# A change to a kernel

A Trainium2 kernel in raw Bass. Each change is traced through the code before it is run; then its result is given, and at the end why.

## The inputs

From the reference program:

~~~python
D_MODEL = 1024
BATCH = 1
SEQ = 512
DEPTH = 1
GRID_W = 64
CTX_LEN = 256
SSD_EXPAND = 2
D_INNER = SSD_EXPAND * D_MODEL
SSD_HEADDIM = 64
SSD_HEADS = D_INNER // SSD_HEADDIM
SSD_GROUPS = 4
SSD_STATE = 128
SSD_CONV = 5
SSD_CHUNK = 128
D_BC = SSD_GROUPS * SSD_STATE
D_XBC = D_INNER + 2 * D_BC
POOL_WINDOWS = (2, 4, 8, 16)
POOL_WIDTH = D_MODEL
POOL_GROUPS = len(POOL_WINDOWS)
POOL_GROUP_DIM = POOL_WIDTH // POOL_GROUPS
IN_SPLITS = (D_INNER, D_INNER + D_XBC, D_INNER + D_XBC + 2 * SSD_HEADS,
             D_INNER + D_XBC + 2 * SSD_HEADS + POOL_WIDTH)
IN_COLS = IN_SPLITS[-1] + 2 * D_MODEL
MOE_GROUPS = 4
MOE_EXPERTS_PER_GROUP = 8
MOE_EXPERTS = MOE_GROUPS * MOE_EXPERTS_PER_GROUP
MOE_TOP_K = 2
D_EXPERT = 512
MOE_BLOCK = 256
DEEPNORM_ALPHA = (2.0 * DEPTH) ** 0.25
DEEPNORM_BETA = (8.0 * DEPTH) ** -0.25
NORM_EPS = 1e-5
HEAD_DIM = 64
ATTN_HEADS = 8
ATTN_WIDTH = ATTN_HEADS * HEAD_DIM
ROPE_DIM = HEAD_DIM // 4
ROPE_THETA = 500000.0
HG_HEADS = 4
def setup_inputs(seed=0):
    out = dict(first_inputs(seed))
    for name, value in second_inputs(seed + 1).items():
        if name != "x":
            out[name + "_2"] = value
    return out
def setup_inputs(seed=0):
    import zlib
    import numpy as np
    out = dict(_drawn_inputs(seed))
    spreads = {}
    factors = {'ctx': 3.192,
     'conv_b': 4.468,
     'd_skip': 3.529,
     'b_router_group': 4.961,
     'b_router_expert': 6.749,
     'ffn1_norm_2': 5.463,
     'mix_norm_2': 3.493,
     'q_norm_2': 8.0,
     'k_norm_2': 8.0,
     'hg_out_norm_2': 7.486,
     'ffn2_norm_2': 7.761}
    for name, (base, spread) in spreads.items():
        noise = np.random.default_rng([zlib.crc32(name.encode()), seed]).standard_normal(out[name].shape)
        drawn = base * np.exp(spread * noise) if base else spread * noise
        out[name] = __import__('jax').numpy.asarray(drawn.astype(out[name].dtype))
    for name, factor in factors.items():
        out[name] = (out[name] * factor).astype(out[name].dtype)
    return out
~~~

## The kernel

This version passes the check below. Parts that the changes do not touch are left out, as marked.

~~~python
from contextlib import ExitStack
import numpy as np
import concourse.bass as bass
from concourse import mybir
F32 = mybir.dt.float32
FR = mybir.dt.float32r
I32 = mybir.dt.int32
U32 = mybir.dt.uint32
ALU = mybir.AluOpType
ACT = mybir.ActivationFunctionType
AX = mybir.AxisListType
ALPHA = 2.0 ** 0.25
# ... lines 13 to 16 left out
NPAIR = 4
NBLK = 32 + NOV
NRAW = 4
NMORE = 5
NHL = 5
WORDS = 53200
AHEAD = 4
# ... lines 24 to 61 left out
class Signal:
    def __init__(self, sem, counted, step=1):
        self.sem, self.counted, self.step = sem, counted, step
        self.n, self.at = 0, {}
    def next(self, key=None):
        self.n += self.step
        if key is not None:
            self.at[key] = self.n
        return self.sem, self.step
    def mark(self, key):
        self.at[key] = self.n
    def when(self, key):
        return self.sem, self.counted.get(key, 1)
    def now(self):
        return self.sem, self.n
class Engine:
    def __init__(self, e):
        self.e, self.passed = e, {}
    def wait_ge(self, sem, value):
        if value > self.passed.get(sem.name, 0):
            self.e.wait_ge(sem, value)
            self.passed[sem.name] = value
class Banks:
    def __init__(self, banks, counted):
        self.banks, self.counted = banks, counted
        self.free = [(i, None, None) for i in range(len(banks))]
        self.of = {}
    def take(self, pe, key):
        i, signal, done = self.free.pop(0)
        if signal is not None:
            pe.wait_ge(*signal.when(done))
        self.of[key] = i
        return self.banks[i]
    def give(self, key, signal, done):
        self.free.append((self.of[key], signal, done))
    def __getitem__(self, key):
        return self.banks[self.counted.get(key, 0)]
# ... lines 99 to 114 left out
class Plan:
    def __init__(self, events):
        self.keys = [(key, kind) for what, key, kind in events if what == "take"]
        self.slot, self.before, self.half, self.half_before = [], [], [], []
# ... lines 119 to 121 left out
        self.split, self.at = 0, 0
        kinds = [what for what, _k, _r in events]
        held = kinds.index("hold") if "hold" in kinds else len(kinds)
# ... lines 125 to 127 left out
        for e, (what, key, _kind) in enumerate(events):
# ... lines 129 to 150 left out
            else:
                self.raw_free = [x for x in self.raw_free if x[0] < NRAW]
                self.slots_now = NRAW
# ... lines 154 to 156 left out
    def advance(self):
# ... lines 158 to 161 left out
        while self.split < min(len(self.slot), self.at + AHEAD):
# ... lines 163 to 168 left out
                if self.slot[n] < self.slots_now:
                    self.raw_free.append((self.slot[n], n))
            self.half.append(half)
# ... lines 172 to 178 stand in the diff
        for n in range(6 * len(small)):
# ... lines 180 to 193 stand in the diff
            n = len(self.order)
            self.tile_of[(j, name, a)] = n
            if not self.small[j]:
                self.first[n] = len(self.part_of)
                self.part_of += [(n, 0), (n, 1)]
            self.order.append((j, name, a))
        self.group[(kind, j)] = len(self.ends)
# ... lines 201 to 206 stand in the diff
    def free(self, sp, n):
        if n in self.first:
            sp.wait_ge(*self.w_lo.when(self.first[n] + 1))
        elif n >= 0:
            sp.wait_ge(*self.pe_out.when(("tile", n)))
    def load(self, sp, end=None):
        while self.loaded < (len(self.order) if end is None else end):
            n = self.loaded
            self.free(sp, self.before[n])
            source = self.source(*self.order[n])
            k = source.shape[1]
            self.nc.sync.dma_start(self.raw(n).rearrange("p (k n) -> p k n", k=k), source).then_inc(
                *self.loads[self.at[n]].next(n))
            self.loaded += 1
    def part(self, h):
        n, p = self.part_of[h]
        i = h % NHL
        return self.halves[:, i, 0, :], self.halves[:, i, 1, :], self.raw(n)[:, 1024 * p:1024 * p + 1024], n
    def hi(self, act, end):
        while self.hi_made < end:
            h = self.hi_made
            hi, _lo, raw, n = self.part(h)
            act.wait_ge(*self.loads[self.at[n]].when(n))
            if h >= NHL:
                act.wait_ge(*self.pe_out.when(("part", h - NHL)))
            self.nc.scalar.activation(hi, raw, ACT.Copy).then_inc(*self.w_hi.next(h))
            self.hi_made += 1
    def lo(self, dve, end):
        while self.lo_made < end:
            h = self.lo_made
            hi, lo, raw, _n = self.part(h)
            dve.wait_ge(*self.w_hi.when(h))
            self.nc.vector.tensor_tensor(lo, raw, hi.bitcast(F32), ALU.subtract).then_inc(*self.w_lo.next(h))
            self.lo_made += 1
# ... lines 241 to 243 left out
        hi, lo, _raw, _n = self.part(h)
        return h, hi.rearrange("p (k n) -> p k n", k=k), lo.rearrange("p (k n) -> p k n", k=k)
    def whole(self, pe, j, name, a, k):
        n = self.tile_of[(j, name, a)]
        pe.wait_ge(*self.loads[self.at[n]].when(n))
        return n, self.raw(n).rearrange("p (k n) -> p k n", k=k)
class Signals:
    def __init__(self, pe_out, dve_out, act_out, gathered, scattered, kept=None):
        self.kept = kept
        self.pe_out, self.dve_out, self.act_out = pe_out, dve_out, act_out
        self.gathered, self.scattered = gathered, scattered
class Tile:
    def __init__(self, n, key, hi, lo):
        self.n, self.key, self.hi, self.lo = n, key, hi, lo
class Weights:
    def __init__(self, nc, I, source, slots, halves, events, loads, w_hi, w_lo, pe_out):
        self.nc, self.I, self.source, self.slots, self.halves = nc, I, source, slots, halves
        self.loads, self.w_hi, self.w_lo, self.pe_out = loads, w_hi, w_lo, pe_out
        self.events, self.plan = [], Plan(events)
        self.n = self.loaded = self.hi_made = self.lo_made = 0
# ... lines 264 to 266 left out
    def take(self, pe, *key, kind="split"):
        n = self.n
        self.n += 1
        self.events.append(("take", key, kind))
        slot, half = (self.plan.slot[n], self.plan.half[n]) if self.plan.keys else (0, 0)
        shape = resolve(self.I, key).shape
        w = shape[1] * shape[2]
        if kind == "raw":
            pe.wait_ge(*self.loads[slot].when(n))
            return Tile(n, key, self.raw(slot, shape), None)
        pe.wait_ge(*(self.w_hi if kind == "whole" else self.w_lo).when(n))
        return Tile(n, key, *(self.halves[:, half, j, 0:w].rearrange("p (a b) -> p a b", a=shape[1]) for j in range(2)))
# ... lines 279 to 285 left out
    def hold(self):
        self.events.append(("hold", None, None))
    def number(self):
        plan = Plan(self.events)
        for n, (_key, kind) in enumerate(plan.keys):
# ... lines 291 to 295 left out
    def load(self, sp, end):
        plan = self.plan
        while self.loaded < min(end, len(plan.keys)):
            n = self.loaded
            key, slot, before = plan.keys[n][0], plan.slot[n], plan.before[n]
            if before is not None and plan.keys[before][1] == "raw":
                sp.wait_ge(*self.pe_out.when(("used", before)))
            elif before is not None:
                sp.wait_ge(*(self.w_hi if plan.keys[before][1] == "whole" else self.w_lo).when(before))
            source = self.source(key)
            self.nc.sync.dma_start(self.raw(slot, source.shape), source).then_inc(*self.loads[slot].next(n))
            self.loaded += 1
    def loads_before(self, i):
        return self.plan.lends[i] if self.plan.keys else 0
    def start_of(self, *key):
        return self.plan.index.get(key, 0)
# ... lines 312 to 322 left out
    def upto(self, key):
        return self.plan.index[key] + 1 if self.plan.keys else 0
    def hi(self, act, *key, taken=False, itself=False):
        while self.hi_made < (self.upto(key) if itself else self.end(key, taken)):
            n = self.hi_made
            self.hi_made += 1
            if self.plan.keys[n][1] == "raw":
                continue
            hi, _lo, raw = self.views(n)
            act.wait_ge(*self.loads[self.plan.slot[n]].when(n))
            if self.plan.half_before[n] is not None:
                act.wait_ge(*self.pe_out.when(("used", self.plan.half_before[n])))
            self.nc.scalar.activation(hi, raw, ACT.Copy).then_inc(*self.w_hi.next(n))
    def lo(self, dve, *key, taken=False, itself=False):
        while self.lo_made < (self.upto(key) if itself else self.end(key, taken)):
            n = self.lo_made
            self.lo_made += 1
            if self.plan.keys[n][1] != "split":
                continue
            hi, lo, raw = self.views(n)
            dve.wait_ge(*self.w_hi.when(n))
            self.nc.vector.tensor_tensor(lo, raw, hi.bitcast(F32), ALU.subtract).then_inc(*self.w_lo.next(n))
def build(nc, I, outT, counted):
    first = counted is None
    counted = counted or {}
    made = {}
    ctx = ExitStack()
    with ctx:
# ... lines 351 to 355 left out
        psum = Banks([ctx.enter_context(nc.psum_tensor(f"bank{i}", [128, 512], F32)) for i in range(8)],
                     counted.get("banks", {}))
        pe, dve, act, pool, sp = (Engine(e) for e in (nc.tensor, nc.vector, nc.scalar, nc.gpsimd, nc.sync))
        pe_out, dve_out, act_out, pool_out = (signal(n) for n in ("pe_out", "dve_out", "act_out", "pool_out"))
# ... lines 360 to 362 left out
        x_load = [signal(f"x_load{i}", 16) for i in range(8 + NPAIR)]
        x_hi, x_lo = signal("x_hi"), signal("x_lo")
# ... lines 365 to 371 left out
        h2_out, tables_in, scattered, result_out = (signal(n, 16) for n in ("h2_out", "tables_in", "scattered", "result_out"))
# ... lines 373 to 375 left out
        y_in = [signal(f"y_in{i}", 16) for i in range(4)]
        arena = ctx.enter_context(nc.sbuf_tensor("arena", [128, WORDS], F32))
        base = nc.sbuf_base - 4 * WORDS
        at = [0]
# ... lines 380 to 404 left out
        YD = nc.dram_tensor("y_scratch", (1024, 1024), F32, kind="Internal").ap()
# ... lines 406 to 408 left out
        HLB = place("HLB", [128, NHL, 2, 1024], FR)
# ... lines 410 to 423 left out
        WROW, WROWS = (place("WROW" + p, [128, NBLK]) for p in ("", "S"))
# ... lines 425 to 506 left out
        XGh, XGl = (here("XG" + p, [128, 8, 128], FR) for p in "hl")
        XG = [here(f"XG{i}", [128, 1024]) for i in range(2)]
        YO = [here(f"YO{i}", [128, 1024]) for i in range(2)]
        pairs = [here("pair2", [128, 2048])]
        EARLY_YI = cur[0]
        GT = here("GT", [128, 512])
        GTh, GTl = (here("GT" + p, [128, 4, 128], FR) for p in "hl")
        pairs.append(here("pair3", [128, 2048]))
        assert cur[0] <= AT + 8192
# ... lines 516 to 521 stand in the diff
        dec_pair = place("dec_pair", [128, 2048], off=DEC)
        phase(W1)
        YI = here("YI", [128, 4, 2, 1024])
# ... lines 525 to 550 left out
        PICK = here("PICK", [128, 512], FR)
        YOh, YOl = (here("YO" + p, [128, 8, 128], FR) for p in "hl")
# ... lines 553 to 586 left out
        earlier = rc(5, 32)
# ... lines 588 to 610 left out
        mm, transpose = nc.tensor.matmul, nc.tensor.transpose
# ... lines 612 to 614 left out
        def K(name, w=128, p=128):
            return km[0:p, KM[name]:KM[name] + w]
# ... lines 617 to 624 left out
        def cols(i, n=1):
            return slice(i * 128, (i + n) * 128)
        ring = Weights(nc, I, lambda k: resolve(I, k),
                       [raw[:, i, :] for i in range(NRAW)] + [early[:, i, :] for i in range(NMORE)], HLB,
                       counted.get("tiles", []), w_load + w_early, w_hi, w_lo, pe_out)
        def prod(bank, parts, start=True, stop=True, ready=None):
# ... lines 631 to 638 left out
        def feature(bank, w, xh, xl, k0=0, n=8, **kw):
# ... lines 640 to 1035 left out
        def pe_router():
            def rows(i, q):
                bank = psum.take(pe, ("hr", i, q))
                pe.wait_ge(*dve_out.when("shifts"))
                for k in range(4):
                    for part in (HTh, HTl):
                        pair = bank[:, 256 * (k // 2):256 * (k // 2) + 256]
                        ins = mm(pair, part[:, 4 * q + k, cols(i)], SHIFT[k % 2], start=(k == 0 and part is HTh), stop=False)
                return ins
# ... lines 1045 to 1090 left out
            def chosen(q):
# ... lines 1092 to 1098 left out
                ins.then_inc(*pe_out.next(("xg", 0, q)))
# ... lines 1100 to 1114 left out
        def pe_weight_row():
# ... lines 1116 to 1119 left out
            ins.then_inc(*pe_out.next("wrow"))
# ... lines 1121 to 1124 left out
        def pe_slots():
# ... lines 1126 to 1130 left out
            ins.then_inc(*pe_out.next("slots"))
            psum.give("slots", dve_out, "ixs")
        def pe_weight_rows():
            bank = psum.take(pe, "wrows")
            pe.wait_ge(*dve_out.when("wrow"))
# ... lines 1136 to 1139 left out
        def pe_experts(tiles, psum, S, blocks):
            def turn_in(j):
                i = j % 2
                for q in range(1 if tiles.small[j] else 2):
# ... lines 1144 to 1147 left out
                    ins.then_inc(*S.pe_out.next(("xg", j, q)))
                    psum.give(("xg", j, q), S.act_out if tiles.small[j] else S.dve_out, ("xg", j, q))
            def gate_up(j):
                for name in ("eg", "eu"):
                    bank = psum.take(pe, (name, j))
                    for a in range(4):
                        pe.wait_ge(*S.dve_out.when(("xg", j, a // 2)))
# ... lines 1155 to 1161 left out
                        S.pe_out.mark(("part", h))
                        if S.kept and j == 0 and name == "eg" and a == 1:
# ... lines 1164 to 1166 left out
                psum.give(("eu", j), S.dve_out, ("g", j))
            def small_gate_up(j):
                pe.wait_ge(*S.act_out.when(("xg", j, 0)))
                bank = psum.take(pe, ("gu", j))
                for a in range(2):
                    n0, gate = tiles.whole(pe, j, "eg", a, 4)
                    n1, up = tiles.whole(pe, j, "eu", a, 4)
# ... lines 1174 to 1179 left out
                                         start=(k == u == 0), stop=(k == 7 and u == 1))
                    ins.then_inc(*S.pe_out.next(("eg" if a == 0 else "eu", j, 3)))
                    S.pe_out.mark(("tile", n0))
# ... lines 1183 to 1188 stand in the diff
                    ins = transpose(bank[:, cols(k)], GT[:, cols(k)], K("ident"))
# ... lines 1190 to 1198 stand in the diff
                        mm(bs[n][:, :], GTl[:, k, :], hi[:, 0, cols(4 * n, 4)], start=False, stop=False)
                        ins = mm(bs[n][:, :], GTh[:, k, :], lo[:, 0, cols(4 * n, 4)], start=False, stop=(k == 3))
                    ins.then_inc(*S.pe_out.next(("yo", j, k)))
                    S.pe_out.mark(("part", h))
                for n in range(2):
                    psum.give(("yo", j, n), S.dve_out if S.kept == j else S.act_out, ("yo", j, n))
            def small_down(j):
                pe.wait_ge(*S.act_out.when(("gt", j)))
                bank = psum.take(pe, ("yo", j, 1))
                for a in range(2):
# ... lines 1209 to 1215 stand in the diff
                    S.pe_out.mark(("tile", n_))
                psum.give(("yo", j, 1), S.act_out, ("yo", j, 1))
            if not S.kept:
                turn_in(0)
            for j in range(len(blocks)):
                (small_gate_up if tiles.small[j] else gate_up)(j)
                if S.kept and j == 0:
# ... lines 1223 to 1251 stand in the diff
                for k in (2 * b, 2 * b + 1):
                    pe.wait_ge(*dve_out.when(("moe", t, k)))
                    mm(psum[("stat", t)][:, half(0)], K("o1024"), XT[:, k, half(t)], start=(k == 0), stop=False)
            def squares(t):
                pe.wait_ge(*pool_out.when(("squares", t)))
                for j in range(2):
                    mm(psum[("stat", t)][:, half(1)], K("o1024"), SQUARES[t][0][:, half(j)], start=False, stop=False)
                pe.wait_ge(*act_out.when(("sq", 2, t, 3)))
                for j in range(2):
                    ins = mm(psum[("stat", t)][:, half(1)], K("o1024"), SQUARES[t][3][:, half(j)], start=False,
                             stop=(j == 1))
                ins.then_inc(*pe_out.next(("stat", t)))
# ... lines 1264 to 1284 stand in the diff
        def pe_ffn_first(name, w1, w3, between):
            tiles = [(w_, f) for f in range(2) for w_ in (w1, w3)]
            ws = []
# ... lines 1288 to 1565 left out
        def act_gate(g):
            def load(j):
                q = 4 * g + j
                act.wait_ge(*spilled[q % 2].when(("wz", q)))
                if q > 1:
                    act.wait_ge(*dve_out.when(("yz", q - 2)))
                nc.scalar.dma_start(ZB[j % 2][:, :], ZD[q]).then_inc(*z_in[j % 2].next(q))
# ... lines 1573 to 1608 left out
        def act_start():
# ... lines 1610 to 1618 left out
            def rows(ks):
                for k in ks:
                    act.wait_ge(*dve_out.when(("xm", k)))
                    activation(HTh[:, k, :], XT[:, k, :], ACT.Copy).then_inc(*act_out.next(("ht", k)))
# ... lines 1623 to 1856 left out
        def act_router():
# ... lines 1858 to 1864 left out
            for q in range(2):
# ... lines 1866 to 1870 left out
                nc.scalar.dma_start(H2_BY_HALF[:, :, q, :], HR[:, :, cols(4 * q, 4)]).then_inc(*h2_out.next(("rows", q)))
# ... lines 1872 to 1880 left out
        def act_experts(tiles, psum, S, blocks):
            def turn_in(j):
                if j:
                    act.wait_ge(*S.pe_out.when(("eu", j - 1, 3)))
                if tiles.small[j]:
                    act.wait_ge(*S.pe_out.when(("xg", j, 0)))
                    activation(XGs, psum[("xg", j, 0)][:, :].rearrange("p (k n) -> p k n", k=4), ACT.Copy).then_inc(
                        *S.act_out.next(("xg", j, 0)))
                    return
                for q in range(2):
                    if S.kept and j == 0 and q == 1:
                        tiles.hi(act, NHL)
                    act.wait_ge(*S.pe_out.when(("xg", j, q)))
                    activation(XGh[:, 4 * q:4 * q + 4, :], psum[("xg", j, q)][:, :].rearrange("p (k n) -> p k n", k=4),
                               ACT.Copy).then_inc(*S.act_out.next(("xg", j, q)))
            def last(j):
                i = j % 2
                tiles.hi(act, tiles.upto("down", j))
                act.wait_ge(*S.pe_out.when(("yo", j, 3)))
                if tiles.small[j]:
                    act.wait_ge(*dve_out.when("wrows"))
                    act.wait_ge(*S.scattered.when(j - 2))
                    activation(YO[i][:, 0:512], psum[("yo", j, 1)][:, :], ACT.Copy,
                               scale=WROWS[:, blocks[j][0]:blocks[j][0] + 1]).then_inc(*S.act_out.next(("yo", j, 1)))
                    return
                act.wait_ge(*dve_out.when("wrow"))
                weight = WROW[:, blocks[j][0]:blocks[j][0] + 1]
                if j == S.kept:
                    for n in range(2):
                        activation(YOh[:, 4 * n:4 * n + 4, :], psum[("yo", j, n)][:, :].rearrange("p (k n) -> p k n", k=4),
                                   ACT.Copy, scale=weight).then_inc(*act_out.next(("yo", j, n)))
                    return
                if j > 1:
                    act.wait_ge(*S.scattered.when(j - 2))
                elif j and S.kept:
                    act.wait_ge(*S.scattered.when("zero"))
                for n in range(2):
                    activation(YO[i][:, cols(4 * n, 4)], psum[("yo", j, n)][:, :], ACT.Copy, scale=weight).then_inc(
                        *S.act_out.next(("yo", j, n)))
            turn_in(0)
            for j in range(len(blocks)):
                tiles.hi(act, tiles.upto("gu", j))
                if j:
                    act.wait_ge(*S.pe_out.when(("gt", j - 1)))
                elif S.kept:
                    act.wait_ge(*dve_out.when("routed"))
                    act.wait_ge(*dve_out.when("ixs"))
                if tiles.small[j]:
                    act.wait_ge(*S.pe_out.when(("eu", j, 3)))
                    activation(GT[:, 0:256], psum[("gu", j)][:, 0:256], ACT.Silu).then_inc(*S.act_out.next(("silu", j)))
                else:
                    act.wait_ge(*S.pe_out.when(("eg", j, 3)))
                    activation(GT[:, :], psum[("eg", j)][:, :], ACT.Silu).then_inc(*S.act_out.next(("silu", j)))
                if j + 1 < len(blocks):
                    turn_in(j + 1)
                if S.kept and 1 <= j < 9:
                    k = j - 1
# ... lines 1938 to 1943 stand in the diff
                act.wait_ge(*S.pe_out.when(("gt", j)))
                if tiles.small[j]:
                    activation(GTs, psum[("gt", j)][:, 0:256].rearrange("p (k n) -> p k n", k=2), ACT.Copy).then_inc(
                        *S.act_out.next(("gt", j)))
                else:
                    activation(GTh[:, :, :], psum[("gt", j)][:, :].rearrange("p (k n) -> p k n", k=4),
                               ACT.Copy).then_inc(*S.act_out.next(("gt", j)))
            last(len(blocks) - 1)
        def act_combine():
            ring.hi(act, "f13", 1, itself=True)
            act.wait_ge(*h2_out.when(("rows", 1)))
            def square(t, b):
                act.wait_ge(*dve_out.when(("moe", t, 2 * b + 1)))
                if t:
                    act.wait_ge(*pool_out.when(("squares", 0)))
# ... lines 1959 to 2002 left out
        def act_ffn(name, w1, w3, w2, after):
            for half in range(2):
                for f in range(11):
# ... lines 2006 to 2012 left out
                    if half:
                        act.wait_ge(*pe_out.when(("down", name)))
# ... lines 2015 to 2195 left out
        def dve_start():
            nc.vector.memset(SC[:, :, :], 0.0).then_inc(*dve_out.next("sc0"))
            dve.wait_ge(*params_in.when("pc"))
            def rows(x, j, h, l, moved, key, ks):
                for k in list(ks) + [None]:
                    if k is not None:
                        tensor_scalar(x[:, k, :], x[:, k, :], mod[:, 8 + k, j:j + 1], mod[:, k, j:j + 1], ALU.mult,
                                      ALU.add).then_inc(*dve_out.next((moved, k)))
                    if k != ks[0]:
                        b = ks[-1] if k is None else k - 1
                        dve.wait_ge(*act_out.when((key, b)))
                        rest(l[:, b, :], x[:, b, :], h[:, b, :], (key, b))
# ... lines 2208 to 2538 left out
                        tensor_scalar(IDR[:, cols(j)], K("ident"), float(j == 1), None, ALU.mult).then_inc(
                            *dve_out.next("shifts"))
# ... lines 2541 to 2568 left out
        def dve_router():
# ... lines 2570 to 2632 left out
            tensor_tensor(earlier[:, 4, :], earlier[:, 3, :], ohs[:, 3, :], ALU.add).then_inc(*dve_out.next("earlier"))
# ... lines 2634 to 2688 left out
            tensor_tensor(Y_, Y_, SL, ALU.subtract).then_inc(*dve_out.next())
# ... lines 2690 to 2703 left out
            tensor_tensor(dia, slv, K("ident", 32), ALU.mult).then_inc(*dve_out.next())
# ... lines 2705 to 2708 left out
            dve.wait_ge(*act_out.when(("xg", 0, 0)))
            tensor_tensor(XGl[:, 0:4, :], psum[("xg", 0, 0)][:, :].rearrange("p (k n) -> p k n", k=4),
                          XGh[:, 0:4, :].bitcast(F32), ALU.subtract).then_inc(*dve_out.next(("xg", 0, 0)))
# ... lines 2712 to 2723 left out
            dve.wait_ge(*act_out.when(("xg", 0, 1)))
            tensor_tensor(XGl[:, 4:8, :], psum[("xg", 0, 1)][:, :].rearrange("p (k n) -> p k n", k=4),
                          XGh[:, 4:8, :].bitcast(F32), ALU.subtract).then_inc(*dve_out.next(("xg", 0, 1)))
# ... lines 2727 to 2747 left out
        def dve_weight_row():
            dve.wait_ge(*pe_out.when("wrow"))
            nc.vector.tensor_copy(WROW[:, :], psum["wrow"][:, 0:NBLK]).then_inc(*dve_out.next("wrow"))
        def dve_slots():
            dve.wait_ge(*pe_out.when("slots"))
            tensor_scalar(ixf, psum["slots"][:, 64:64 + 2 * NBLK].rearrange("p (a n) -> p a n", a=2), 2.0, K("half", 1),
                          ALU.mult, ALU.add).then_inc(*dve_out.next())
# ... lines 2755 to 2759 left out
        def dve_experts(tiles, psum, S, blocks):
            def turn_in(j):
                if tiles.small[j]:
                    return
                for q in range(2):
                    h, l = XGh[:, 4 * q:4 * q + 4, :], XGl[:, 4 * q:4 * q + 4, :]
                    dve.wait_ge(*S.act_out.when(("xg", j, q)))
                    tensor_tensor(l, psum[("xg", j, q)][:, :].rearrange("p (k n) -> p k n", k=4), h.bitcast(F32),
                                  ALU.subtract).then_inc(*S.dve_out.next(("xg", j, q)))
            def last(j):
                tiles.lo(dve, tiles.upto("down", j))
                if j != S.kept:
                    return
                nc.vector.tensor_copy(tok31, ix[:, 0, 31:32]).then_inc(*dve_out.next())
                tiles.free(dve, tiles.last_in[11])
                dve.wait_ge(*dve_out.now())
# ... lines 2776 to 2788 stand in the diff
                dve_slots()
            else:
                turn_in(0)
            for j in range(len(blocks)):
                tiles.lo(dve, tiles.upto("gu", j))
                if S.kept and j == 0:
# ... lines 2795 to 2800 stand in the diff
                else:
                    tensor_tensor(GT[:, :], GT[:, :], psum[("eu", j)][:, :], ALU.mult).then_inc(*S.dve_out.next(("g", j)))
                if j + 1 < len(blocks):
                    turn_in(j + 1)
                if S.kept and j == 0:
                    for k in range(2):
                        normed(k)
                if S.kept and j < 5:
                    moved(3 + j)
                if S.kept and j < 6:
                    normed(2 + j)
                if j:
                    last(j - 1)
                if not tiles.small[j]:
                    dve.wait_ge(*S.act_out.when(("gt", j)))
                    tensor_tensor(GTl[:, :, :], psum[("gt", j)][:, :].rearrange("p (k n) -> p k n", k=4),
                                  GTh[:, :, :].bitcast(F32), ALU.subtract).then_inc(*S.dve_out.next(("gt", j)))
            last(len(blocks) - 1)
        def dve_combine():
# ... lines 2820 to 2822 left out
            def both(i):
                dve.wait_ge(*y_in[i].when("y"))
                tensor_tensor(YI[:, i, 0, :], YI[:, i, 0, :], YI[:, i, 1, :], ALU.add).then_inc(*dve_out.next(("yl", i)))
            def moe(t, b):
                dve.wait_ge(*pe_out.when(("yl", t, b)))
                for j in range(2):
                    k = 2 * b + j
                    scalar_tensor_tensor(out=XT[:, k, half(t)], in0=psum[("yl", t, b)][:, half(j)],
                                         scalar=mod[:, 40 + k, 0:1], in1=XT[:, k, half(t)], op0=ALU.mult,
                                         op1=ALU.add).then_inc(*dve_out.next(("moe", t, k)))
            def variance(t):
                dve.wait_ge(*pe_out.when(("stat", t)))
                dve.wait_ge(*act_out.when(("mm", 2, t)))
                tensor_tensor(SQ[:, half(t)], psum[("stat", t)][:, half(1)], SQ[:, half(t)], ALU.subtract).then_inc(
                    *dve_out.next(("var", 2, t)))
            def centre(t, *ks):
                for k in ks:
                    tensor_tensor(XT[:, k, half(t)], XT[:, k, half(t)], psum[("stat", t)][:, half(0)],
                                  ALU.subtract).then_inc(*dve_out.next(("centred", 2, t, k)))
# ... lines 2842 to 2847 left out
            def remainder(t, *ks):
                for k in ks:
                    dve.wait_ge(*act_out.when(("ln2", t, k)))
                    scalar_tensor_tensor(out=HTl[:, k, half(t)], in0=XT[:, k, half(t)], scalar=C("n1", k),
# ... lines 2852 to 2870 stand in the diff
            scaled(0, 0, 1)
            centre(0, 2, 3)
            remainder(0, 0)
            moe(1, 2)
# ... lines 2875 to 2877 left out
            moe(1, 3)
            scaled(0, 4, 5)
            remainder(0, 2, 3)
# ... lines 2881 to 2887 stand in the diff
                    scaled(1, k)
                if k < 6:
                    centre(1, k + 2)
# ... lines 2891 to 2898 left out
        def dve_scaled(name, k):
            dve.wait_ge(*act_out.when((name, k)))
            scalar_tensor_tensor(out=HTl[:, k, :], in0=XT[:, k, :], scalar=C(name, k), in1=HTh[:, k, :].bitcast(F32),
                                 op0=ALU.mult, op1=ALU.subtract).then_inc(*dve_out.next((name, k)))
# ... lines 2903 to 3163 left out
        def pool_branches(gating):
            def fetch(key, src):
                n = fetches.index(key)
                i = n % 4
                if n > 3:
                    last = fetches[n - 4]
# ... lines 3170 to 3229 left out
        def pool_experts(tiles, S, blocks):
# ... lines 3231 to 3233 left out
                    pool.wait_ge(*S.pe_out.when(("xg", j - 2, 0 if tiles.small[j - 2] else 1)))
# ... lines 3235 to 3243 left out
            def scatter(j):
# ... lines 3245 to 3253 left out
                nc.gpsimd.indirect_dma_start(
                    YD, bass.IndirectOffsetOnAxis(ap=ix[:, 1, b:b + 1], axis=0), YO[i][:, :], None,
                    bounds_check=1023, oob_is_err=False).then_inc(*S.scattered.next(j))
            def no_rows():
# ... lines 3258 to 3261 left out
                nc.gpsimd.indirect_dma_start(
                    YD, bass.IndirectOffsetOnAxis(ap=ix[:, 1, 31:32], axis=0), YO[1][:, :], None,
                    bounds_check=1023, oob_is_err=False).then_inc(*S.scattered.next("zero"))
# ... lines 3265 to 3269 left out
            for j in range(len(blocks)):
                if j + 2 < len(blocks):
                    if j + 2 == S.kept:
                        pool.wait_ge(*S.pe_out.when(("xg", j, 0 if tiles.small[j] else 1)))
                        nc.gpsimd.memset(XG[1][:, :], 0.0).then_inc(*pool_out.next("xg"))
                        pool.wait_ge(*pool_out.when("xg"))
# ... lines 3276 to 3338 left out
        def weights(j, name, a):
# ... lines 3340 to 3345 left out
                w = I[name][bass.ds(found[j], 1)].rearrange("e p k n -> p (e k) n")
            return w[:, 2 * a:2 * a + 2, :] if name == "ed" else w[:, 4 * a:4 * a + 4, :]
        others_at = [2, 3, 10, 6, 8, 7, 9, 11]
# ... lines 3349 to 3356 stand in the diff
        pool_branches(gatings[3])
        ring.load(sp, ring.start_of("f11", 0))
        sp.wait_ge(*w_lo.when(ring.start_of("wo", 7)))
        sp.wait_ge(*w_lo.when(ring.start_of("wr", 0)))
        sp.wait_ge(*pe_out.when(("used", ring.start_of("wr", 1))))
        tiles.load(sp, 2)
        sp.wait_ge(*pe_out.when(("used", ring.start_of("wo", 7))))
        tiles.load(sp, 4)
        sp.wait_ge(*pe_out.when(("square", 1)))
        sp.wait_ge(*act_out.when("std"))
        tiles.load(sp, 5)
        sp.wait_ge(*pe_out.when(("rows", 0)))
        tiles.load(sp, 7)
        sp.wait_ge(*pe_out.when(("rows", 1)))
        tiles.load(sp, 9)
        sp.wait_ge(*pe_out.when("offset"))
        tiles.load(sp, 10)
# ... lines 3374 to 3377 left out
        pool.wait_ge(*pe_out.when(("xg", 0, 1)))
        pool.wait_ge(*h2_out.when(("rows", 1)))
# ... lines 3380 to 3382 left out
        S = Signals(pe_out, dve_out, act_out, gathered, scattered, kept=31)
# ... lines 3384 to 3390 left out
        for s in (pe_out, dve_out, act_out):
            s.mark("experts")
# ... lines 3393 to 3397 left out
        with nc.If(nov > 0):
# ... lines 3399 to 3401 left out
            for e in engines:
                for s in (pe_out, dve_out, act_out):
                    e.wait_ge(*s.when("experts"))
                e.wait_ge(*scattered.when(30))
            others = {}
            def theirs(j, name, a):
                if j not in others:
                    others[j] = nc.sync.value_load(eidi[0:1, j:j + 1], min_val=0, max_val=31)
# ... lines 3410 to 3416 stand in the diff
            act_experts(tiles2, psum2, S, blocks)
            dve_experts(tiles2, psum2, S, blocks)
            pool_experts(tiles2, S, blocks)
            for e in engines:
                for s in (o_pe, o_dve, o_act, S.scattered):
                    e.wait_ge(*s.now())
# ... lines 3423 to 3438 stand in the diff
        dve_combine()
        pool_combine()
        pe_ffn("n1", "f11", "f13", "f12", between)
        act_ffn("n1", "f11", "f13", "f12", "nm")
        dve_ffn("n1", "f11", "f13", "f12", "nm")
# ... lines 3444 to 3458 left out
        table = {name: s.at for name, s in made.items()}
        table.update(tiles=ring.events, banks=psum.of, o_banks=psum2.of)
# ... lines 3461 to 3575 left out
def kernel(**inputs):
# ... lines 3577 to 3580 left out
    counted = program(_bacc.Bacc("TRN2", target_bir_lowering=False, num_devices=1), arrays, None)
# ... lines 3582 to 3585 left out
~~~

## The check

Each version is built for the chip and then run in the instruction-level simulator with its race detector on. The run must end, and the outputs must be finite and agree with the reference within bounds. A version can fail by a data race, a semaphore race, a deadlock, NaN or inf, wrong values, a read of memory that it has not written, or a refusal by the build. The simulator fills memory that was never written with NaN and refuses most reads of bytes that still belong to an earlier tile.

## Change 1, to the kernel above

~~~diff
--- before.py
+++ after.py
@@ -172,7 +172,7 @@
             self.half_before.append(before)
             self.split += 1
 class ExpertTiles:
-    def __init__(self, nc, small, source, slots, at, halves, loads, hi_made, lo_made, pe_out):
+    def __init__(self, nc, small, source, slots, at, halves, loads, hi_made, lo_made, pe_out, kept=False):
         self.nc, self.small, self.source, self.slots, self.halves = nc, small, source, slots, halves
         self.loads, self.w_hi, self.w_lo, self.pe_out = loads, hi_made, lo_made, pe_out
         self.at, self.before, had = at, [], {}
@@ -180,14 +180,17 @@
             self.before.append(had.get(self.at[n], -1))
             had[self.at[n]] = n
         self.last_in = had
+        self.kept = len(small) - 1 if kept else None
         self.order, self.tile_of, self.first, self.part_of, self.ends, self.group = [], {}, {}, [], [], {}
         self.loaded = self.hi_made = self.lo_made = 0
         n = len(small)
         for j in range(n + 1):
+            if kept and j == n - 1:
+                self.add(j - 1, "down", [("ed", 0), ("ed", 1)])
             if j < n:
                 self.add(j, "gu", [("eg", 0), ("eu", 0), ("eg", 1), ("eu", 1)] if small[j]
                          else [("eg", 0), ("eg", 1), ("eu", 0), ("eu", 1)])
-            if j:
+            if j and not (kept and j == n - 1):
                 self.add(j - 1, "down", [("ed", 0), ("ed", 1)])
     def add(self, j, kind, tiles):
         for name, a in tiles:
@@ -201,6 +204,10 @@
         self.ends.append(len(self.part_of))
     def upto(self, kind, j):
         g = self.group[(kind, j)]
+        if j == self.kept:
+            return self.ends[g] + (2 if kind == "gu" else 0)
+        if (kind, j + 2) == ("down", self.kept):
+            return self.ends[g] + AHEAD
         return min(self.ends[g] + AHEAD, self.ends[min(g + 1, len(self.ends) - 1)])
     def raw(self, n):
         return self.slots[self.at[n]]
@@ -516,6 +523,7 @@
         phase(AT + 8192)
         pairs = [here(f"pair{i}", [128, 2048]) for i in range(2)] + pairs
         XGs = place("XGs", [128, 4, 128], off=W1)[:, :, :]
+        GTs_last = XG[0][:, 0:256].rearrange("p (k n) -> p k n", k=2)
         GTs = place("GTs", [128, 2, 128], off=EARLY_YI + 512)[:, :, :]
         ht_pairs = [place(f"ht_pair{i}", [128, 2048], off=HT_AT + 2048 * i) for i in range(4)]
         tmp_pair = place("tmp_pair", [128, 2048], off=TMP_AT + 1024)
@@ -1183,6 +1191,15 @@
                     S.pe_out.mark(("tile", n1))
                 psum.give(("gu", j), S.dve_out, ("g", j))
             def turn_mid(j):
+                if j == S.kept:
+                    for h in range(2):
+                        bank = psum.take(pe, ("gt", j, h))
+                        pe.wait_ge(*S.dve_out.when(("g", j, h)))
+                        for k in range(2):
+                            ins = transpose(bank[:, cols(k)], GT[:, cols(2 * h + k)], K("ident"))
+                        ins.then_inc(*S.pe_out.next(("gt", j, h)))
+                        psum.give(("gt", j, h), S.dve_out, ("gt", j, h))
+                    return
                 bank = psum.take(pe, ("gt", j))
                 pe.wait_ge(*S.dve_out.when(("g", j)))
                 for k in range(2 if tiles.small[j] else 4):
@@ -1190,9 +1207,12 @@
                 ins.then_inc(*S.pe_out.next(("gt", j)))
                 psum.give(("gt", j), S.act_out if tiles.small[j] else S.dve_out, ("gt", j))
             def down(j):
-                pe.wait_ge(*S.dve_out.when(("gt", j)))
+                if j != S.kept:
+                    pe.wait_ge(*S.dve_out.when(("gt", j)))
                 bs = [psum.take(pe, ("yo", j, n)) for n in range(2)]
                 for k in range(4):
+                    if j == S.kept:
+                        pe.wait_ge(*S.dve_out.when(("gt", j, k // 2)))
                     h, hi, lo = tiles.split(pe, j, "ed", k, 1)
                     for n in range(2):
                         mm(bs[n][:, :], GTh[:, k, :], hi[:, 0, cols(4 * n, 4)], start=(k == 0), stop=False)
@@ -1209,7 +1229,7 @@
                     n_, w = tiles.whole(pe, j, "ed", a, 2)
                     for kk in range(2):
                         k = 2 * a + kk
-                        g = GTs[:, k % 2, 64 * (k // 2):64 * (k // 2) + 64]
+                        g = (GTs_last if j + 1 == S.kept else GTs)[:, k % 2, 64 * (k // 2):64 * (k // 2) + 64]
                         for n in range(2):
                             ins = mm(bank[64 * n:64 * n + 64, :], g, w[:, kk, cols(4 * n, 4)], start=(k == 0), stop=(k == 3))
                     ins.then_inc(*S.pe_out.next(("yo", j, 1 + 2 * a)))
@@ -1223,29 +1243,35 @@
                     pe_weight_rows()
                 if j + 1 < len(blocks):
                     turn_in(j + 1)
-                if j:
+                if S.kept and j == S.kept - 1:
+                    turn_mid(j)
+                    down(j - 1)
+                    small_down(j)
+                    continue
+                if j and j != S.kept:
                     (small_down if tiles.small[j - 1] else down)(j - 1)
                 turn_mid(j)
             down(len(blocks) - 1)
         def half(t):
             return slice(256 * t, 256 * t + 256)
+        Y_ORDER = (1, 0, 2, 3)
         SQUARES = ((TMP[0], TMP[1], TMP[2], TMP[3]), (TMP[1], TMP[2], TMP[4], TMP[5]))
         def pe_combine():
+            def turn(t, b):
+                bank = psum.take(pe, ("yl", t, b))
+                for i in range(2):
+                    pe.wait_ge(*dve_out.when(("yl", 2 * t + i)))
+                    for j in range(2):
+                        mm(bank[:, cols(2 * j + i)], YI[:, 2 * t + i, 0, cols(2 * b + j)], K("ident"),
+                           start=(i == j == 0), stop=False)
             def kept(t, b):
-                bank = psum.take(pe, ("yl", t, b))
+                bank = psum[("yl", t, b)]
                 pe.wait_ge(*dve_out.when("pick"))
                 for j in range(2):
                     k = 2 * b + j
                     pe.wait_ge(*dve_out.when(("yo", 31, k // 4)))
-                    mm(bank[:, half(j)], YOh[:, k, :], PICK[:, half(t)], start=(j == 0), stop=False)
-                    mm(bank[:, half(j)], YOl[:, k, :], PICK[:, half(t)], start=False, stop=False)
-            def turn(t, b):
-                bank = psum[("yl", t, b)]
-                for i in range(2):
-                    pe.wait_ge(*dve_out.when(("yl", 2 * t + i)))
-                    for j in range(2):
-                        ins = mm(bank[:, cols(2 * j + i)], YI[:, 2 * t + i, 0, cols(2 * b + j)], K("ident"), start=False,
-                                 stop=(i == 1 and j == 1))
+                    mm(bank[:, half(j)], YOh[:, k, :], PICK[:, half(t)], start=False, stop=False)
+                    ins = mm(bank[:, half(j)], YOl[:, k, :], PICK[:, half(t)], start=False, stop=(j == 1))
                 ins.then_inc(*pe_out.next(("yl", t, b)))
                 psum.give(("yl", t, b), dve_out, ("moe", t, 2 * b + 1))
             def rows(t, b):
@@ -1264,21 +1290,21 @@
                 psum.give(("stat", t), dve_out, ("centred", 2, t, 7))
             psum.take(pe, ("stat", 0))
             for b in range(4):
-                kept(0, b)
+                turn(0, b)
+            turn(1, 0)
+            kept(0, 0)
+            for b in range(3):
+                kept(0, b + 1)
+                rows(0, b)
             kept(1, 0)
-            kept(1, 1)
+            rows(0, 3)
             psum.take(pe, ("stat", 1))
-            turn(0, 0)
+            turn(1, 1)
+            turn(1, 2)
+            squares(0)
+            turn(1, 3)
             for b in range(3):
-                turn(0, b + 1)
-                rows(0, b)
-            kept(1, 2)
-            rows(0, 3)
-            kept(1, 3)
-            turn(1, 0)
-            squares(0)
-            for b in range(3):
-                turn(1, b + 1)
+                kept(1, b + 1)
                 rows(1, b)
             rows(1, 3)
             return lambda: squares(1)
@@ -1938,6 +1964,21 @@
                     act.wait_ge(*dve_out.when(("xn", k)))
                     activation(XT[:, k, :], XT[:, k, :], ACT.Identity, scale=ag_[:, k:k + 1],
                                bias=ab_[:, k:k + 1]).then_inc(*act_out.next(("ln1", k)))
+                if S.kept and j == S.kept - 1:
+                    act.wait_ge(*S.pe_out.when(("gt", j)))
+                    activation(GTs_last, psum[("gt", j)][:, 0:256].rearrange("p (k n) -> p k n", k=2), ACT.Copy).then_inc(
+                        *S.act_out.next(("gt", j)))
+                    last(j - 1)
+                    last(j)
+                    continue
+                if j == S.kept:
+                    tiles.hi(act, tiles.upto("down", j))
+                    for h in range(2):
+                        act.wait_ge(*S.pe_out.when(("gt", j, h)))
+                        activation(GTh[:, 2 * h:2 * h + 2, :],
+                                   psum[("gt", j, h)][:, 0:256].rearrange("p (k n) -> p k n", k=2),
+                                   ACT.Copy).then_inc(*S.act_out.next(("gt", j, h)))
+                    continue
                 if j:
                     last(j - 1)
                     act.wait_ge(*S.pe_out.when(("yo", j - 1, 3)))
@@ -2776,13 +2817,6 @@
                 for i in range(4):
                     tensor_scalar(PICK[:, cols(i)], K("iota"), 128.0 * i, tok31, ALU.add, ALU.is_equal).then_inc(
                         *dve_out.next("pick"))
-                for n in range(2):
-                    dve.wait_ge(*act_out.when(("yo", j, n)))
-                    dve.wait_ge(*dve_out.when("wrow"))
-                    scalar_tensor_tensor(out=YOl[:, 4 * n:4 * n + 4, :],
-                                         in0=psum[("yo", j, n)][:, :].rearrange("p (k n) -> p k n", k=4),
-                                         scalar=WROW[:, 31:32], in1=YOh[:, 4 * n:4 * n + 4, :].bitcast(F32), op0=ALU.mult,
-                                         op1=ALU.subtract).then_inc(*dve_out.next(("yo", j, n)))
             if S.kept:
                 tiles.lo(dve, 3)
                 dve_weight_row()
@@ -2795,6 +2829,21 @@
                     dve_weight_rows()
                 dve.wait_ge(*S.act_out.when(("silu", j)))
                 dve.wait_ge(*S.pe_out.when(("eu", j, 3)))
+                if j == S.kept:
+                    for h in range(2):
+                        tensor_tensor(GT[:, 256 * h:256 * h + 256], GT[:, 256 * h:256 * h + 256],
+                                      psum[("eu", j)][:, 256 * h:256 * h + 256], ALU.mult).then_inc(
+                            *S.dve_out.next(("g", j, h)))
+                    S.dve_out.mark(("g", j))
+                    tiles.lo(dve, tiles.upto("gu", j) + 1)
+                    for h in range(2):
+                        dve.wait_ge(*S.act_out.when(("gt", j, h)))
+                        tensor_tensor(GTl[:, 2 * h:2 * h + 2, :],
+                                      psum[("gt", j, h)][:, 0:256].rearrange("p (k n) -> p k n", k=2),
+                                      GTh[:, 2 * h:2 * h + 2, :].bitcast(F32), ALU.subtract).then_inc(
+                            *S.dve_out.next(("gt", j, h)))
+                    S.dve_out.mark(("gt", j))
+                    continue
                 if tiles.small[j]:
                     tensor_tensor(GT[:, 0:256], GT[:, 0:256], psum[("gu", j)][:, 256:512], ALU.mult).then_inc(
                         *S.dve_out.next(("g", j)))
@@ -2852,19 +2901,22 @@
                                          in1=HTh[:, k, half(t)].bitcast(F32), op0=ALU.mult, op1=ALU.subtract).then_inc(
                         *dve_out.next(("n1", t, k)))
                     dve_out.mark(("n1", k))
+            def last_rows(n):
+                dve.wait_ge(*act_out.when(("yo", 31, n)))
+                dve.wait_ge(*dve_out.when("wrow"))
+                scalar_tensor_tensor(out=YOl[:, 4 * n:4 * n + 4, :],
+                                     in0=psum[("yo", 31, n)][:, :].rearrange("p (k n) -> p k n", k=4),
+                                     scalar=WROW[:, 31:32], in1=YOh[:, 4 * n:4 * n + 4, :].bitcast(F32), op0=ALU.mult,
+                                     op1=ALU.subtract).then_inc(*dve_out.next(("yo", 31, n)))
+            for i in Y_ORDER:
+                both(i)
+            last_rows(0)
+            last_rows(1)
+            for b in range(4):
+                moe(0, b)
             ring.lo(dve, "f11", 0, itself=True)
-            both(0)
+            moe(1, 0)
             ring.lo(dve, "f13", 0, itself=True)
-            both(1)
-            moe(0, 0)
-            moe(0, 1)
-            ring.lo(dve, "f11", 1, itself=True)
-            moe(0, 2)
-            both(2)
-            moe(0, 3)
-            both(3)
-            ring.lo(dve, "f13", 1, itself=True)
-            moe(1, 0)
             variance(0)
             centre(0, 0, 1)
             moe(1, 1)
@@ -2881,7 +2933,9 @@
             centre(0, 6, 7)
             scaled(0, 6, 7)
             remainder(0, 4, 5, 6, 7)
+            ring.lo(dve, "f11", 1, itself=True)
             variance(1)
+            ring.lo(dve, "f13", 1, itself=True)
             centre(1, 0, 1)
             for k in range(9):
                 if k < 8:
@@ -3349,8 +3403,8 @@
         raw_pairs = [raw[:, 2 * i:2 * i + 2, :].rearrange("p a b -> p (a b)") for i in range(2)]
         tiles = ExpertTiles(nc, [j > 1 and j % 2 == 0 for j in range(32)], weights,
                             raw_pairs + [p[:, :] for p in pairs + ht_pairs + [tmp_pair, dec_pair]],
-                            [0, 1, *others_at, *12 * [0, 1, 4, 5, *others_at], *4 * [4, 5, 0, 1, *others_at]],
-                            HLB, x_load, x_hi, x_lo, pe_out)
+                            [0, 1, *others_at, *15 * [0, 1, 4, 5, *others_at], 2, 3],
+                            HLB, x_load, x_hi, x_lo, pe_out, kept=True)
         pe_branches(gatings[0])
         act_branches(gatings[1])
         dve_branches(gatings[2])
@@ -3410,7 +3464,8 @@
                 w = I[name][bass.ds(others[j], 1)].rearrange("e p k n -> p (e k) n")
                 return w[:, 2 * a:2 * a + 2, :] if name == "ed" else w[:, 4 * a:4 * a + 4, :]
             tiles2 = ExpertTiles(nc, [False] * NOV, theirs, raw_pairs, 3 * NOV * [0, 1], HLB, o_load, o_hi, o_lo, o_pe)
-            psum2 = Banks([psum.banks[i] for i, _s, _d in psum.free], counted.get("o_banks", {}))
+            held = [psum.of[("yo", 31, n)] for n in range(2)]
+            psum2 = Banks([psum.banks[i] for i, _s, _d in psum.free if i not in held], counted.get("o_banks", {}))
             blocks = [(32 + j, j) for j in range(NOV)]
             tiles2.load(sp)
             pe_experts(tiles2, psum2, S, blocks)
@@ -3423,16 +3478,19 @@
         nc.end_ifs()
         for e, p in zip(engines, passed):
             e.passed = p
-        for i in (0, 1, 4):
+        ring.hold()
+        rows = YD.rearrange("(t p k) n -> t p k n", p=128, k=2)
+        sp.wait_ge(*scattered.when(30))
+        sp.wait_ge(*pe_out.when(("yo", 30, 3)))
+        sp.wait_ge(*pe_out.when(("xg", 31, 1)))
+        for i in Y_ORDER:
+            if i == 0:
+                sp.wait_ge(*pe_out.when(("eu", 31, 3)))
+            elif i == 3:
+                tiles.free(sp, tiles.last_in[4])
+            nc.sync.dma_start(YI[:, i, :, :], rows[i]).then_inc(*y_in[i].next("y"))
+        for i in (0, 1):
             tiles.free(sp, tiles.last_in[i])
-        ring.hold()
-        ring.load(sp, ring.start_of("f11", 0) + NRAW)
-        sp.wait_ge(*pe_out.when(("eu", 31, 3)))
-        sp.wait_ge(*scattered.when(30))
-        rows = YD.rearrange("(t p k) n -> t p k n", p=128, k=2)
-        for i in range(4):
-            nc.sync.dma_start(YI[:, i, :, :], rows[i]).then_inc(*y_in[i].next("y"))
-        sp.wait_ge(*y_in[3].when("y"))
         ring.load(sp, len(ring.plan.keys))
         between = pe_combine()
         act_combine()
~~~

### Trace

1. Hunks in order.
- `ExpertTiles`: adds `kept`; down30 is listed before gu31; `upto` gets special ends.
- `GTs_last` lies on `XG[0][:, 0:256]`.
- `turn_mid(31)`: two banks, keys `("gt",31,h)`; `down(31)` waits per half.
- `small_down(30)` reads `GTs_last`.
- PE trip 30: `turn_mid`, `down(29)`, `small_down(30)`.
- `pe_combine`: `turn` takes and starts the bank, `kept` ends it.
- ACT: branches for trips 30 and 31.
- DVE: the `YOl` block moves to `last_rows`; trip 31 in halves; `ring.lo` calls move.
- New slot list; `psum2` loses two banks.
- SP: `YI` loads in order 1, 0, 2, 3 with new waits.

2. Slots. 10 + 15·12 + 2 = 192 = 6·32. The last group starts at 178: gu30 is 178–181 (slots 0, 1, 4, 5), down29 182–183 (2, 3), down30 184–185 (10, 6), gu31 186–189 (8, 7, 9, 11), down31 190–191 (2, 3). Load 190 waits for `w_lo` of tile 182's second part, made in DVE trip 30. `last_in[11]` is 189, a split tile; DVE issues its `lo` before `last(31)` waits on it.

3. Half ring, NHL = 5. With P = end of gu29: down29 is P..P+3, gu31 P+4..P+11, down31 P+12..P+15. `upto` gives gu30 P+4, down29 P+8, down30 P+8, gu31 P+14, down31 P+16. Can `hi` wait on a part behind it? In ACT `last(29)`, h = P+7 waits for part P+2, in `down(29)`, which needs lo P..P+3 from the head of DVE trip 30. In trip 31, h = P+13 waits for part P+8, the first eu part, whose lo precedes lo P+13. h = P+14 and P+15 wait for P+9 and P+10, inside `gate_up(31)`. DVE makes lo P+14 before the `gt` halves and P+15 in `last(31)`, which `down(31)` needs only at k = 3. The skipped DVE `last(30)` only asked for P+8, already made by `last(29)`. No cycle.

4. `GTs_last`. `GTs` sits at `EARLY_YI + 512`, on `GTh`, which `down(29)` now reads after `turn_mid(30)`. ACT writes `GTs_last` after `pe_out ("gt",30)`. `XG[0]` was last read by `turn_in(30)`'s transposes in trip 29; the PSUM page of the Trainium skill states that matmuls start and complete in program order, so that wait covers them. Block 31 has i = 1, so it uses `XG[1]`. `small_down(30)` waits for `act_out ("gt",30)`. Shape [128, 2, 128] F32 matches `GTs`.

5. Removed wait. The `continue` at trip 31 skips `act.wait_ge(("yo",30,3))`. Is the `GTh` write then unordered? Its last reader is `down(29)`, and `last(29)` waited for `("yo",29,3)`; `last(30)` waited for `("yo",30,3)` too. `GTl` follows through `act_out ("gt",31,h)`. Silu 31 waits for `("gt",30)`, which is still emitted. PE no longer emits `("gt",31)`, and no printed line waits for it. The marks `("g",31)` and `("gt",31)` on DVE follow the last half. PE reads `GT[:, 0:256]` while DVE writes 256:512, disjoint bytes.

6. Banks, FIFO of 8. Takes run gt29, gu30, xg31a, xg31b, gt30, yo29a, yo29b, yo30, then eg31 (gt29's bank), eu31 (gu30's), gt31a (xg31a's), gt31b (xg31b's), yo31a (gt30's), yo31b (yo29a's). Each release rests on earlier PE work only. The free list is then yo29b, yo30, eg31, eu31, gt31a, gt31b, yo31a, yo31b. `stat 0`, `turn(0,0..3)` and `turn(1,0)` take the first six. Would a seventh take precede `last_rows`? The seventh is `("stat",1)`, which waits for `dve_out ("yo",31,0)`; `last_rows` needs only ACT's `last(31)` and the four `both`. `turn(1,1)` waits for `("yo",31,1)`, `turn(1,2)` for `("moe",0,1)`, `turn(1,3)` for `("moe",0,3)`, all behind `kept(0,·)`, issued earlier. `last_rows` reads its bank only after `act_out ("yo",31,n)`, so two engines never share it.

7. Accumulation. `turn` sets `start` only at i = j = 0. By the PSUM page, that flag clears the bits of the whole bank, and later writes overwrite where clear and add where set. The order cols 0, 2, 1, 3 fills all 512 columns once; `kept` then adds on `half(0)` and `half(1)` without `start`. No second start reaches that bank before `moe` releases it. The sum equals the old one in another order.

8. Overflow branch. The yo31 banks stay unread until after the `If`; `held` keeps them out of `psum2`. Six banks serve seven takes a trip: gt j gets eg j's bank, eg j+1 eu j's, eu j+1 xg(j+1)a's, xg(j+2)b yo(j−1)a's, yo(j)b gt j's, each freed by work that needs only earlier PE instructions. With `kept` None every new test compares an integer with None and is false.

9. `YI` loads. The new waits fit a layout in which `W1` starts at `XGh`; the `phase` line that fixes it is left out. On that layout: `YI[0]` covers `XGh`/`XGl`, wait `("eu",31,3)`. `YI[1]` covers `XG[0]`/`XG[1]`, waits `("yo",30,3)` for `GTs_last` and `("xg",31,1)`. `YI[2]` covers `YO`, wait `scattered.when(30)`, the last count of that semaphore, which also orders the `YD` read. `YI[3]` covers pair2, slot 4 (two raw pairs, pair0, pair1, pair2), wait on tile 180. Each load has its own `y_in[i]`.

10. Ring. `raw` is slots 0 and 1; SP waits for tiles 178 and 179 before `ring.load`. The dropped `y_in[3]` wait guarded different bytes than `raw`. `ring.hi` overwrites `HLB` only after ACT's `last(31)` waited for `("yo",31,3)`, the last expert read.

11. DVE combine order. `moe(1,0)` needs `kept(1,0)`, which precedes the `("stat",1)` take. `variance(0)` needs `squares(0)`, behind `turn(1,2)`, freed by `("moe",0,1)`. `moe(1,1)` needs `kept(1,1)`, behind `turn(1,3)`. The lo of `f13` 1 now follows `variance(1)`, which needs `squares(1)`, called as `between`. If PE took that tile before `between`, the two would block each other; those lines of `pe_ffn_first` are left out.

12. Weighing. The printed lines show no fault: parts, banks and aliases each close on a quoted wait. The riskiest new access is the load of `YI[:, 1]` over `GTs_last`, closed by `sp.wait_ge(*pe_out.when(("yo", 30, 3)))`. The open point is the place of `between` in step 11, which would mean a deadlock but rests on unprinted lines. The forecast is a pass.

Verdict before the run: it passes the check (chance of passing: 76 in 100).

### Result

The version passed the check. It also gave the right result on a Trainium2 chip.

## Why change 1 passed

A near version failed with a data race:

~~~text
PsumBankConflict: PSUM bank conflict (core 0): Activation READ(bank0) and the earlier PE WRITE(bank0) both use PSUM bank 0, partitions 0-31, and nothing orders them: the earlier instruction is PE instruction #6131 and engine Activation is only synchronized with PE instructions through #6129.
Prior Instruction I-12003 :  PE Matmult out=[dt.float32@bank0_set+384:[[512, 128], [1, 128]]] in=[dt.float32@km_51_set:[[1858, 128], [1, 128]], dt.float32@GT_147_set+384:[[512, 128], [1, 128]]] start_tensor_calc=True stop_tensor_calc=True is_transpose=True tile_size=(128, 128) tile_position=(0, 0)  update:S[pe_out]++1
[cut]
~~~

From that version to this one:

~~~diff
--- before.py
+++ after.py
@@ -1192,13 +1192,14 @@
                 psum.give(("gu", j), S.dve_out, ("g", j))
             def turn_mid(j):
-                bank = psum.take(pe, ("gt", j))
                 if j == S.kept:
                     for h in range(2):
+                        bank = psum.take(pe, ("gt", j, h))
                         pe.wait_ge(*S.dve_out.when(("g", j, h)))
-                        for k in (2 * h, 2 * h + 1):
-                            ins = transpose(bank[:, cols(k)], GT[:, cols(k)], K("ident"))
+                        for k in range(2):
+                            ins = transpose(bank[:, cols(k)], GT[:, cols(2 * h + k)], K("ident"))
                         ins.then_inc(*S.pe_out.next(("gt", j, h)))
-                    psum.give(("gt", j), S.dve_out, ("gt", j))
+                        psum.give(("gt", j, h), S.dve_out, ("gt", j, h))
                     return
+                bank = psum.take(pe, ("gt", j))
                 pe.wait_ge(*S.dve_out.when(("g", j)))
                 for k in range(2 if tiles.small[j] else 4):
@@ -1976,5 +1977,5 @@
                         act.wait_ge(*S.pe_out.when(("gt", j, h)))
                         activation(GTh[:, 2 * h:2 * h + 2, :],
-                                   psum[("gt", j)][:, 256 * h:256 * h + 256].rearrange("p (k n) -> p k n", k=2),
+                                   psum[("gt", j, h)][:, 0:256].rearrange("p (k n) -> p k n", k=2),
                                    ACT.Copy).then_inc(*S.act_out.next(("gt", j, h)))
                     continue
@@ -2839,5 +2840,5 @@
                         dve.wait_ge(*S.act_out.when(("gt", j, h)))
                         tensor_tensor(GTl[:, 2 * h:2 * h + 2, :],
-                                      psum[("gt", j)][:, 256 * h:256 * h + 256].rearrange("p (k n) -> p k n", k=2),
+                                      psum[("gt", j, h)][:, 0:256].rearrange("p (k n) -> p k n", k=2),
                                       GTh[:, 2 * h:2 * h + 2, :].bitcast(F32), ALU.subtract).then_inc(
                             *S.dve_out.next(("gt", j, h)))
~~~

The tightest spot is the split `turn_mid` for block 31: ScalarE copies half 0 into `GTh` while PE still transposes half 1. The rule comes from the Trainium skill, "PSUM — Partial Sum Buffer": two engines on one bank and 32-partition quadrant collide even at different columns, so the guard goes by bank.

`bank = psum.take(pe, ("gt", j, h))` inside the `h` loop gives each half its own bank. ScalarE reads `psum[("gt", j, h)][:, 0:256]` after `S.pe_out.when(("gt", j, h))`, which follows the last write into that bank. VectorE reads it after `S.act_out.when(("gt", j, h))`.

The near version took one bank, `("gt", j)`, for both halves. The message names I-12003, a transpose from `GT` +384 into `bank0` +384, which is `cols(3)` of half 1, PE instruction #6131. Activation is synchronized only through #6129, two earlier, which fits k = 1, the end of half 0. The reader's line is cut, but the message names an Activation read, and the only ScalarE instruction between the waits for `("gt", j, 0)` and `("gt", j, 1)` is the h = 0 copy of columns 0:256. The columns are disjoint and the bank is shared, so message and skill page agree. The near version on a chip: not run.

The unsplit path keeps one bank safely because `("gt", j)` is incremented after the last transpose.

The trace in hindsight. The forecast was right. Steps 2, 3 and 6 carried it; their slot, part and bank counts recount correctly. Step 6 listed gt31a and gt31b as separate banks but never tested ScalarE's read of half 0 against PE's write of half 1, and step 12 ranked another access as riskiest.

Step 8 is false in "every new test compares an integer with None and is false": the two `j != S.kept` tests are true, which keeps the old path. It is also false in "The yo31 banks stay unread until after the `If`": ScalarE's `last(31)` copies them into `YOh` in `act_experts`, before the `If`; only VectorE's read in `last_rows` comes after it. Step 10's "the last expert read" holds only when the overflow branch is skipped: `tiles2` also uses `HLB`, and the waits at the end of the `If` cover those reads.

Step 9 rested on the left-out `W1` layout and on an unprinted `scatter` for "the last count"; step 10's "different bytes than `raw`" was a guess. The result settles step 11's doubt about `between`: no deadlock.

To carry over. When a PE result in PSUM is split so that another engine starts on the first part early, check that each part has its own bank (or quadrant), or that the reader waits for the last PE write into the bank, or that PE waits for the reader before it writes the next part; disjoint columns do not protect it.
